# A change to a kernel

A Trainium2 kernel in raw Bass. Each change is traced through the code before it is run; then its result is given, and at the end why.

## The inputs

From the reference program:

~~~python
D_MODEL = 2048
BATCH = 1
SEQ = 256
DEPTH = 1
SSM_GROUP = 16
SSM_WIDTH = D_MODEL // 2
SSM_GROUPS = SSM_WIDTH // SSM_GROUP
SSM_STATE = 64
DT_MIN = 0.001
DT_MAX = 0.1
N_HEADS = 16
QK_NOPE = 128
QK_ROPE = 64
V_HEAD = 128
Q_LORA = 512
KV_LORA = 512
ROPE_THETA = 10000.0
BLOCK_Q = 128
N_BRANCHES = 2
GATE_WIDTH = N_BRANCHES * D_MODEL
IN_WIDTH = SSM_WIDTH + Q_LORA + KV_LORA + QK_ROPE + GATE_WIDTH
D_FF = -(-8 * D_MODEL // (3 * 256)) * 256
DEEPNORM_ALPHA = (2.0 * DEPTH) ** 0.25
DEEPNORM_BETA = (8.0 * DEPTH) ** -0.25
LN_EPS = 1e-5
RMS_EPS = 1e-6
kernel_name = "hybrid_s5_mla_gated_deepnorm"
~~~

The reference program's inputs, by name, type and shape:

~~~text
x: float32 [1, 256, 2048]
positions: int32 [1, 256]
w_in: float32 [1, 2048, 6208]
ssm_lambda_re: float32 [1, 64, 64]
ssm_lambda_im: float32 [1, 64, 64]
ssm_log_dt: float32 [1, 64]
ssm_b_re: float32 [1, 64, 64, 16]
ssm_b_im: float32 [1, 64, 64, 16]
ssm_c_re: float32 [1, 64, 16, 64]
ssm_c_im: float32 [1, 64, 16, 64]
ssm_d: float32 [1, 64, 16]
w_glu: float32 [1, 1024, 4096]
q_norm_g: float32 [1, 512]
w_uq: float32 [1, 512, 3072]
kv_norm_g: float32 [1, 512]
w_ukv: float32 [1, 512, 4096]
w_out: float32 [1, 2048, 2048]
ln1_g: float32 [1, 2048]
ln1_b: float32 [1, 2048]
w_ffn_gate: float32 [1, 2048, 5632]
w_ffn_up: float32 [1, 2048, 5632]
w_ffn_down: float32 [1, 5632, 2048]
ln2_g: float32 [1, 2048]
ln2_b: float32 [1, 2048]
~~~

## The kernel

This version passes the check below. Parts that the changes do not touch are left out, as marked.

~~~python
from contextlib import ExitStack
import numpy as np
import concourse.bass as bass
from concourse import mybir
P = 128
TOK = 256
D = 2048
SSM_W, LORA, ROPE, HEADS = 1024, 512, 64, 16
GROUP, STATE = 16, 64
D_FF = 5632
ALPHA = 2.0 ** 0.25
LN_EPS, RMS_EPS = 1e-5, 1e-6
SM_SCALE = 1.0 / (192.0 ** 0.5)
KT = D // P
FT = D_FF // P
# ... lines 16 to 18 left out
RING = 4
HG = HEADS // 4
# ... lines 21 to 23 left out
PT = PAIRS // HG
# ... lines 25 to 27 left out
HEAD_PER, HEAD_HOLE = 24, 5
GLU0 = HEAD0 + HEAD_PER * HG
GLU_PER = 4
OUT0 = GLU0 + GLU_PER * 8
OUT_PER = 8
FFN0 = OUT0 + OUT_PER * 4
FFN_PER, FFN_TURNS = 8, FT // 2
DOWN0 = FFN0 + FFN_PER * FFN_TURNS
DOWN_PER = 22
HEAD_REAL = HEAD_PER - 1
D_HEAD0 = HEAD0 - FRONT_HOLES
D_GLU0 = D_HEAD0 + HEAD_REAL * HG
D_OUT0 = D_GLU0 + 32
D_FFN0 = D_OUT0 + 32
D_DOWN0 = D_FFN0 + FFN_PER * FFN_TURNS
C_ID, C_MASK, C_T, C_ONES, C_INVF, C_HALFPI, C_RMSEPS, C_LNEPS = 0, 128, 384, 640, 768, 769, 770, 771
C_N = 772
P_CG, P_D, P_G1, P_B1 = 0, 8, 16, 32
P_N = 48
# ... lines 47 to 50 left out
NEG = -1.0e30
F32 = mybir.dt.float32
F32R = mybir.dt.float32r
I32 = mybir.dt.int32
ALU = mybir.AluOpType
ACT = mybir.ActivationFunctionType
POOL_HEAD = (10, 13, 16, 19)
DVE_HEAD = tuple(k for k in range(HEAD_PER) if k != HEAD_HOLE and k not in POOL_HEAD)
# ... lines 59 to 66 stand in the diff
DVE_HEAD_STEPS = 63
DVE_GLU_STEPS = 2
DVE_OUT_STEPS = 2
class Steps:
    def __init__(self, eng, sem):
        self.eng, self.sem, self.base, self.n = eng, sem, 0, 0
    def __call__(self, ins):
        ins.then_inc(self.sem, 1)
        self.n += 1
    def wait(self):
        self.eng.wait_ge(self.sem, self.base + self.n)
# ... lines 78 to 83 left out
def build(nc, slabs, x, pos, consts, cols, ssm, ssm_b, ssm_c, ln_rows, out):
    with ExitStack() as ctx:
        def sem(name):
            return ctx.enter_context(nc.semaphore(name))
# ... lines 88 to 95 left out
        col = at("col", o, [P, P_N]); o += 192
        stats = at("stats", o, [P, 2, 4, 6]); o += 192
        moments = at("moments", o, [P, 2, 2]); o += 32
        rstd = at("rstd", o, [P, 2]); o += 32
# ... lines 100 to 102 left out
        xT = at("xT", a0, [P, KT, 2, TOK], F32R)
        rows = at("rows", a0, [P, 2, D])
        gb = at("gb", a0 + 16384, [P, 2, D])
# ... lines 106 to 113 left out
        mixT = at("mixT", a1, [P, KT, 2, TOK], F32R)
        hT = at("hT", a1, [P, KT, 2, TOK], F32R)
        a2 = a1 + 32768
        kmat = at("kmat", a2, [P, PT, P])
        tmp = at("tmp", a2, [P, 4, TOK])
# ... lines 119 to 121 left out
        mla = at("mla", o, [P, KT, TOK])
        xrow = at("xrow", o, [P, 2, D]); o += 16384
        gate = at("gate", o, [P, KT, TOK]); o += 16384
# ... lines 125 to 146 left out
        assert o <= a3 + FT * 2 * TOK * 4 and a3 + FT * 2 * TOK * 4 + 4 * PAIRS <= nc.sbuf_usable_end
        bpar = at("bpar", a1, [P, 2, PAIRS, GROUP])
        bprod = at("bprod", a1 + 4096, [P, 4, PAIRS * GROUP])
        posi = at("posi", a2, [P, TOK], I32)
        ang = at("ang", a2 + 1024, [P, 3, TOK])
        squares = at("squares", a1 + 24576, [P, 8, TOK])
        rinv = at("rinv", a2, [P, 2, TOK])
# ... lines 154 to 160 stand in the diff
        raw_ready = [sem(f"raw_ready{s}") for s in range(RING)]
        hi_ready, lo_dve, lo_pool, slab_used = sem("hi_ready"), sem("lo_dve"), sem("lo_pool"), sem("slab_used")
        half_done, row_free = sem("half_done"), sem("row_free")
        tile_free = [sem(f"tile_free{b}") for b in range(2)]
        rope_read, glu_a_read = sem("rope_read"), sem("glu_a_read")
        in_x = [sem(f"in_x{n}") for n in range(4)]
        in_ident, in_cst, in_ssm, in_small, in_rows, in_gb = sem("in_ident"), sem("in_cst"), sem("in_ssm"), sem("in_small"), sem("in_rows"), sem("in_gb")
        out_stored = sem("out_stored")
        dve_step, act_step = sem("dve_step"), sem("act_step")
        xt_psum, xt_hi, xt_lo = sem("xt_psum"), sem("xt_hi"), sem("xt_lo")
        ssm_exp, ssm_phase, ssm_trig = sem("ssm_exp"), sem("ssm_phase"), sem("ssm_trig")
        rope_phase, rope_trig = sem("rope_phase"), sem("rope_trig")
        sq_ready, ss_psum, rms_root, c_ready, c_hi, c_lo = (sem(n) for n in (
            "sq_ready", "ss_psum", "rms_root", "c_ready", "c_hi", "c_lo"))
        phase_ready, trig_ready, bu_psum, rotated, states_ready = (
            sem(n) for n in ("phase_ready", "trig_ready", "bu_psum", "rotated", "states_ready"))
        pad_zero, u_zero, c_zero, k_zero, in_u, in_d, in_y = (sem(n) for n in (
            "pad_zero", "u_zero", "c_zero", "k_zero", "in_u", "in_d", "in_y"))
        b_base, c_base, b_powers, c_powers, wt_psum, wb_ready, k_psum, k_ready, y_psum, y_ready = (sem(n) for n in (
            "b_base", "c_base", "b_powers", "c_powers", "wt_psum", "wb_ready", "k_psum", "k_ready", "y_psum", "y_ready"))
        qk_ready, scores, max_ready, exp_done, prob_ready, pt_psum, pt_copied = (
            sem(n) for n in ("qk_ready", "scores", "max_ready", "exp_done", "prob_ready",
                             "pt_psum", "pt_copied"))
        o_psum, o_read, v_ready = sem("o_psum"), sem("o_read"), sem("v_ready")
# ... lines 185 to 192 stand in the diff
            "shift_ready", "out_normed", "out_scaled", "out_ready_pool"))
        def blocks(a):
            return a[:].rearrange("p c n (b g x) -> p c n b g x", b=STEP, g=2)
        block = ctx.enter_context(nc.Block())
        @block.sync
        def _(sy):
            def load(at_dram, s, done, count):
                sy.wait_ge(done, count)
                sy.dma_start(raw[:, s:s + 1, :], slabs[bass.ds(at_dram, 1)].rearrange("a p n -> p a n")
                             ).then_inc(raw_ready[s], 16)
            def skip(s, done, count):
                sy.wait_ge(done, count)
                sy.sem_inc(raw_ready[s], 16)
            def late(v):
                return lo_dve, v - RING - GLU0 + LO_GLU + 1
            x_v = x.rearrange("(t p) d -> p t d", p=P)
            def load_x(n):
                cut = slice(n * 512, (n + 1) * 512)
                sy.dma_start(xrow[:, :, cut], x_v[:, :, cut]).then_inc(in_x[n], 16)
            def first_slab(s):
                sy.dma_start(raw[:, s:s + 1, :], slabs[s:s + 1].rearrange("a p n -> p a n")
                             ).then_inc(raw_ready[s], 16)
            sy.dma_start(cst[:, 0:P], consts[:, 0:P]).then_inc(in_ident, 16)
# ... lines 216 to 221 left out
            sy.dma_start(sp[:, 0:3, :], ssm).then_inc(in_ssm, 16)
            sy.dma_start(cst[:, P:C_N], consts[:, P:C_N]).then_inc(in_cst, 16)
            first_slab(2)
            first_slab(3)
            load(4, 0, lo_dve, 1)
            load(5, 1, lo_dve, 2)
            sy.dma_start(bpar[:], ssm_b).then_inc(in_small, 16)
            load(6, 2, lo_dve, 3)
            sy.dma_start(cP[:], ssm_c).then_inc(in_small, 16)
            sy.dma_start(col[:], cols).then_inc(in_small, 16)
            sy.dma_start(posi[:], pos.to_broadcast([P, TOK])).then_inc(in_small, 16)
            for b in range(STEP):
                for q in range(4):
                    sy.dma_start(d4[32 * b:32 * b + 32, q, :], cols[32 * q:32 * q + 32, P_D:P_D + UT]).then_inc(in_d, 16)
            load(7, 3, lo_dve, 4)
            with sy.Fori(2, FRONT_TURNS - 1) as i:
                for k in range(FRONT_PER):
                    load(i * FRONT_PER + k, k, lo_dve, i * FRONT_PER + k - (RING - 1))
            for k in range(FRONT_PER):
                v = (FRONT_TURNS - 1) * FRONT_PER + k
                if k < FRONT_PER - FRONT_HOLES:
                    load(v, k, lo_dve, v - (RING - 1))
                else:
                    skip(k, lo_dve, v - (RING - 1))
# ... lines 246 to 249 left out
            def spread_u(n):
                if n == 0:
                    sy.wait_ge(u_zero, 2)
                    for e in range(2):
                        sy.wait_ge(tile_free[e], FREE0[e])
                for b, q in pieces(n):
                    j = (b + 1) % STEP
                    sy.dma_start(u4[32 * b:32 * b + 32, q:PAIRS:4, shift(b):shift(b) + NC],
                                 ustage[32 * q:32 * q + 32, :, j, :]).then_inc(in_u, 16)
            def gather_y(m0, m1, n):
                if n == 0:
                    sy.wait_ge(bu_psum, HG)
                    sy.wait_ge(y_ready, m1 + 1)
                for b, q in pieces(n):
                    j = (b + 1) % STEP
                    sy.dma_start(yb[32 * q:32 * q + 32, m0:m1, j, :],
                                 u4[32 * b:32 * b + 32, 4 * m0 + q:4 * m1:4, shift(b):shift(b) + NC]).then_inc(in_y, 16)
            def head_loads(i, spread=False, gather=False):
                for k in range(HEAD_PER):
                    before = k - RING - (RING if k - RING == HEAD_HOLE else 0)
                    if before < 0:
                        done, count = lo_dve, i * N_DVE + (LO_HEAD + before + 1)
                    elif before in POOL_HEAD:
                        done, count = lo_pool, i * N_POOL + (POOL_HEAD.index(before) + 1)
                    else:
                        done, count = lo_dve, i * N_DVE + (LO_HEAD + DVE_HEAD.index(before) + 1)
                    if k == HEAD_HOLE:
                        skip(k % RING, done, count)
                    else:
                        load(i * HEAD_REAL + D_HEAD0 + k - (k > HEAD_HOLE), k % RING, done, count)
                    if spread and k in U_AT:
                        spread_u(U_AT.index(k))
                    if gather and k in Y_AT:
                        gather_y(0, UT - 2, Y_AT.index(k))
            head_loads(0, spread=True)
            with sy.Fori(1, HG - 1) as i:
                head_loads(i)
            head_loads(HG - 1, gather=True)
            def rows_in(i):
                sy.wait_ge(slab_used, GLU0)
                sy.dma_start(rows[:, :, bass.ds(i * 512, 512)],
                             x_v[:, :, bass.ds(i * 512, 512)]).then_inc(in_rows, 16)
            for k in range(8):
                load(D_GLU0 + k, k % RING, *late(GLU0 + k))
# ... lines 294 to 297 left out
            with sy.Fori(2, 4) as i:
                for k in range(4):
                    load(i * 4 + D_GLU0 + k, k, *late(i * 4 + GLU0 + k))
                rows_in(i)
            with sy.Fori(0, 4) as i:
                for k in range(4):
                    load(i * 4 + (D_GLU0 + 16) + k, k, *late(i * 4 + (GLU0 + 16) + k))
                sy.dma_start(gb[:, :, bass.ds(i * 512, 512)],
                             ln_rows[0:1, :, bass.ds(i * 512, 512)].to_broadcast([P, 2, 512])).then_inc(in_gb, 16)
            with sy.Fori(0, 8) as i:
# ... lines 308 to 329 stand in the diff
            for t, (c0, c1, c2) in enumerate(OUT_CUT):
                sy.wait_ge(out_ready, 2 * t + 1)
                store(t, c0, c1)
                if t == 0:
                    sy.wait_ge(out_ready, 2)
                    store(0, c1, c2)
                sy.wait_ge(out_ready_pool, t + 1)
                store(t, c2, D)
            sy.wait_ge(out_ready, 4)
            store(1, c1, c2)
            sy.wait_ge(out_stored, 6 * 16)
        def low_part(eng, unit, v, s, done, empty_after=0):
# ... lines 342 to 352 stand in the diff
                nc.gpsimd.memset(u4[:, :, c:c + 1], 0.0).then_inc(u_zero, 1)
            nc.gpsimd.memset(ca[:], 0.0).then_inc(c_zero, 1)
            nc.gpsimd.memset(wpad[:], 0.0).then_inc(pad_zero, 1)
            for i in range(HG):
                if i:
                    po.wait_ge(y_psum, i)
# ... lines 359 to 378 stand in the diff
                po.wait_ge(out_normed, t + 1)
                nc.gpsimd.tensor_tensor(rows[:, t, c2:], rows[:, t, c2:], gb[:, 0, c2:], ALU.mult).then_inc(out_scaled, 1)
                po.wait_ge(out_scaled, t + 1)
                nc.gpsimd.tensor_tensor(rows[:, t, c2:], rows[:, t, c2:], gb[:, 1, c2:], ALU.add).then_inc(out_ready_pool, 1)
        @block.scalar
        def _(ac):
            st = Steps(ac, act_step)
            def high(i, start, per, k, hole=(), empty=0):
                if k % per in hole:
                    return
                s = (start + k) % RING
                v = i * per + (start + k)
                if isinstance(i, int) and i == 0 and start + k < RING:
                    ac.wait_ge(raw_ready[s], 16)
                else:
                    ac.wait_ge(raw_ready[s], i * (16 * per // RING) + 16 * ((start + k) // RING + 1))
                    ac.wait_ge(slab_used, v - (RING - 1))
                while (k + 1 + empty) % per in hole:
                    empty += 1
                nc.scalar.activation(whi[:, s, :], raw[:, s, :], ACT.Copy).then_inc(hi_ready, 1 + empty)
            for k in range(8):
# ... lines 400 to 402 left out
                if k == 3:
                    high(0, 0, FRONT_PER, 0)
            for k in (1, 2, 3):
                high(0, 0, FRONT_PER, k)
# ... lines 407 to 409 left out
            def front_copy(i, e, slot):
                ac.wait_ge(slab_used, i * 4 + 2 * e + 2)
                nc.scalar.activation(zT[:, bass.ds(slot, 1), :], ps[:, e:e + 1, 0:TOK], ACT.Copy).then_inc(tile_free[e], 1)
            def u_copy(m):
                e = (m + 1) % 2
                ac.wait_ge(slab_used, 2 * m + 20)
                nc.scalar.activation(ustage[:, m, :, :].rearrange("p j k -> p k j"),
                                     ps[:, e, 0:TOK].rearrange("p (k j) -> p k j", j=STEP), ACT.Copy).then_inc(tile_free[e], 1)
            high(0, FRONT0, FRONT_PER, RING)
            high(0, FRONT0, FRONT_PER, RING + 1)
# ... lines 420 to 422 left out
            high(0, FRONT0, FRONT_PER, RING + 2)
            ac.wait_ge(ssm_phase, 2)
            nc.scalar.activation(sp[:, 5, :], theta[:, 0:PAIRS], ACT.Sin, scale=TWO_PI).then_inc(ssm_trig, 1)
            st(nc.scalar.activation(sp[:, 6, :], theta[:, 0:PAIRS], ACT.Abs))
            st.wait()
            nc.scalar.activation(sp[:, 6, :], sp[:, 6, :], ACT.Sin, scale=-TWO_PI,
                                 bias=cst[:, C_HALFPI:C_HALFPI + 1]).then_inc(ssm_trig, 1)
            high(0, FRONT0, FRONT_PER, RING + 3)
            front_copy(0, 1, 1)
            with ac.Fori(1, 4) as i:
# ... lines 433 to 440 left out
            nc.scalar.activation(ropecs[:, 0, :], ropecs[:, 0, :], ACT.Sin, scale=-1.0,
                                 bias=cst[:, C_HALFPI:C_HALFPI + 1]).then_inc(rope_trig, 1)
# ... lines 443 to 454 left out
            for n in range(2):
                ac.wait_ge(ss_psum, n + 1)
                nc.scalar.activation(rinv[:, n, :], ps[:, SC + n, 0:TOK], ACT.Sqrt, scale=1.0 / LORA,
                                     bias=cst[:, C_RMSEPS:C_RMSEPS + 1]).then_inc(rms_root, 1)
# ... lines 459 to 477 left out
            def trig(n, part):
                if part == 0:
                    ac.wait_ge(phase_ready, n + 1)
                    nc.scalar.activation(sinT[:], cosT[:], ACT.Sin, scale=TWO_PI).then_inc(trig_ready, 1)
# ... lines 482 to 485 left out
                nc.scalar.activation(cosT[:], cosT[:], ACT.Sin, scale=-TWO_PI,
                                     bias=cst[:, C_HALFPI:C_HALFPI + 1]).then_inc(trig_ready, 1)
# ... lines 488 to 490 left out
            def y_high(m):
                ac.wait_ge(y_act, 1 if m < UT - 2 else 2)
                ac.wait_ge(y_psum, HG)
                nc.scalar.activation(yT[:, m, 0, :].rearrange("p (k j) -> p j k", j=STEP), yb[:, m], ACT.Copy).then_inc(y_hi, 1)
            def head_turn(i, last=False):
                def hp(k):
                    high(i, HEAD0, HEAD_PER, k, (HEAD_HOLE,))
                def latent(k, to, h):
                    if h % 2 == 0:
                        ac.wait_ge(half_done, i * 6 + (k + h // 2 + 1))
                    else:
                        ac.wait_ge(slab_used, i * HEAD_PER + (HEAD0 + k + h // 2 + 1))
# ... lines 503 to 509 left out
                def tanh_gate(g):
                    ac.wait_ge(slab_used, i * HEAD_PER + (HEAD0 + 10 + 2 * g))
# ... lines 512 to 514 left out
                    nc.scalar.activation(to, ps[:, g % 2:g % 2 + 1, 0:TOK], ACT.Tanh, scale=0.5).then_inc(tile_free[g % 2], 1)
# ... lines 516 to 518 left out
                def base():
                    ac.wait_ge(pad_zero, i + 1)
                    for g in range(2):
                        half = slice(64 * g, 64 * g + 64)
                        nc.scalar.activation(blocks(wpad)[half, :, :, STEP - 1, g, :],
                                             bbar[half, :, bass.ds(i * PT, PT), :], ACT.Copy).then_inc(b_base, 1)
                    ac.wait_ge(c_zero, 1)
                    for g in range(2):
                        half = slice(64 * g, 64 * g + 64)
                        nc.scalar.activation(blocks(ca)[half, :, :, STEP - 1, g, :].rearrange("p c n x -> p n c x"),
                                             cP[half, bass.ds(i * PT, PT), :, :], ACT.Copy).then_inc(c_base, 1)
# ... lines 530 to 545 left out
                def values_out():
                    for t in range(2):
                        if t == 0:
                            ac.wait_ge(half_done, i * 6 + 6)
                        else:
                            ac.wait_ge(slab_used, i * HEAD_PER + HEAD0 + 8)
# ... lines 552 to 589 left out
            with ac.Fori(0, HG - 1) as i:
                head_turn(i)
            head_turn(HG - 1, last=True)
# ... lines 593 to 595 left out
            def glu_high(i, k):
                high(i, GLU0, GLU_PER, k + RING)
            def gate_tanh(i, e):
                ac.wait_ge(slab_used, i * GLU_PER + (GLU0 + 2 * e + 2))
                nc.scalar.activation(tmpB[:, e, :], ps[:, 2 * e + 1, 0:TOK], ACT.Tanh, scale=0.5).then_inc(glu_tanh, 1)
            def mix_high(kt, e):
                ac.wait_ge(mix_sum, kt + 1)
                nc.scalar.activation(mixT[:, bass.ds(kt, 1), 0, :], tmpB[:, 4 + e:5 + e, :], ACT.Copy, scale=0.5).then_inc(mix_hi, 1)
            def glu_turn(i, first):
                if not first:
# ... lines 606 to 614 left out
            with ac.Fori(1, 8) as i:
                glu_turn(i, False)
            mix_high(KT - 1, 1)
            def norm_root(t, count):
                ac.wait_ge(var_ready, count)
                nc.scalar.activation(rstd[:, t:t + 1], moments[:, t, 1:2], ACT.Sqrt, bias=cst[:, C_LNEPS:C_LNEPS + 1]
                                     ).then_inc(root_ready, 1)
            def first_root():
                nc.scalar.activation(start[:, 5:6], cst[:, C_ONES:C_ONES + 1], ACT.Sqrt)
            with ac.Fori(0, 3) as i:
                for k in range(OUT_PER):
                    high(i, OUT0, OUT_PER, k + RING)
            for k in range(RING):
                high(3, OUT0, OUT_PER, k + RING)
            first_root()
            norm_root(0, 1)
# ... lines 631 to 646 stand in the diff
                    high(i, FFN0, FFN_PER, 4 * e + 3 + RING)
                    ac.wait_ge(ffn_prod, i * 2 + e + 1)
                    nc.scalar.activation(act[:, bass.ds(i * 2 + e, 1), 0, :], tmp[:, 3:4, :], ACT.Copy).then_inc(act_hi, 1)
            ffn_turn(0, True)
            with ac.Fori(1, FFN_TURNS) as i:
                ffn_turn(i, False)
            with ac.Fori(0, DOWN_PER - 1) as i:
                for k in range(4):
                    high(i, DOWN0, 4, k + RING)
            first_root()
            for t in range(2):
# ... lines 658 to 660 left out
                nc.scalar.activation(rows[:, t, c2:], rows[:, t, c2:], ACT.Identity, bias=sm[:, t:t + 1],
                                     scale=rstd[:, t:t + 1]).then_inc(out_normed, 1)
        @block.tensor
        def _(pe):
            mm = nc.tensor.matmul
            def head_low(i, k):
                if k in POOL_HEAD:
                    pe.wait_ge(lo_pool, i * N_POOL + (POOL_HEAD.index(k) + 1))
                else:
# ... lines 670 to 677 stand in the diff
                for n, kt in enumerate(kts):
                    hi = whi[:, s, (b + n) * P:(b + n + 1) * P]
                    lo = wlo[:, s, (b + n) * P:(b + n + 1) * P]
                    mm(ps[:, bank, 0:TOK], hi, src[:, kt, 0, :], start=(first and n == 0), stop=False)
                    mm(ps[:, bank, 0:TOK], hi, src[:, kt, 1, :], start=False, stop=False)
                    ins = mm(ps[:, bank, 0:TOK], lo, src[:, kt, 0, :], start=False,
                             stop=(last and n == len(kts) - 1))
                return ins
            def feature_tile(bank, s, b, src, kts, first, last):
                for n, kt in enumerate(kts):
                    hi = whi[:, s, (b + n) * P:(b + n + 1) * P]
                    lo = wlo[:, s, (b + n) * P:(b + n + 1) * P]
                    mm(ps[:, bank, :], hi, src[:, kt].rearrange("p a t -> p (a t)"),
                       start=(first and n == 0), stop=False)
                    done = last and n == len(kts) - 1
                    ins = mm(ps[:, bank, TOK:512], lo, src[:, kt, 0, :], start=False, stop=done)
                return ins
            def row_tile(bank, s, t, src, kts, first, last):
                for n, kt in enumerate(kts):
                    hi, lo = whi[:, s, n * 512:(n + 1) * 512], wlo[:, s, n * 512:(n + 1) * 512]
                    xh, xl = src[:, kt, 0, t * P:(t + 1) * P], src[:, kt, 1, t * P:(t + 1) * P]
                    mm(ps[:, bank, :], xh, hi, start=(first and n == 0), stop=False)
# ... lines 700 to 713 left out
            def front_half(i, e, h, empty_after=0):
                pe.wait_ge(lo_dve, i * 4 + (2 * e + h + 1))
                fold_tile(e, 2 * e + h, 0, xT, range(8 * h, 8 * h + 8), h == 0, h == 1
                          ).then_inc(slab_used, 1 + empty_after)
# ... lines 718 to 729 left out
            with pe.Fori(1, 6) as i:
# ... lines 731 to 742 left out
            with pe.Fori(0, HG) as i:
# ... lines 744 to 746 left out
                def latent_tiles(k, n0, n_tiles, src0, extra=0):
# ... lines 748 to 753 left out
                    ins.then_inc(slab_used, 1 + extra)
# ... lines 755 to 820 left out
                def gate_half(n):
# ... lines 822 to 828 left out
                    ins.then_inc(slab_used, 1)
# ... lines 830 to 838 left out
                for h in range(2):
# ... lines 840 to 844 left out
                    ins.then_inc(slab_used, 1)
# ... lines 846 to 858 left out
            for half in (0, 1):
                for e in range(2):
                    if half == 0:
                        pe.wait_ge(tile_free[e], HG * HEAD_TILES + FREE0[e])
                        late_low(GLU0 + e)
# ... lines 864 to 866 left out
                    if half == 1:
                        ins.then_inc(slab_used, 1)
            def glu_tile(i, e):
                late_low(i * GLU_PER + (GLU0 + e))
                fold_tile(e, e, 0, yT, range(UT), True, True).then_inc(slab_used, 1)
            pe.wait_ge(rotated, HG + 1)
            glu_tile(0, 2)
            glu_tile(0, 3)
            with pe.Fori(1, 8) as i:
# ... lines 876 to 878 left out
            def panel(src, src_ready, n_slabs, slot0, v, low, m):
                def part(k, t):
                    if t == 0:
                        pe.wait_ge(src_ready, 2 * k + 2)
                        low(v + k)
                    if k == 0:
                        row_bank(m + t)
                    ins = row_tile(t, (slot0 + k) % RING, t, src, (2 * k, 2 * k + 1), k == 0, k == n_slabs - 1)
                    if t == 0 and k == n_slabs - 1:
                        ins.then_inc(half_done, 1)
                    if t == 1:
                        ins.then_inc(slab_used, 1)
                for k in range(n_slabs - RING):
                    part(k, 0)
                    part(k, 1)
                for t in range(2):
                    for k in range(n_slabs - RING, n_slabs):
                        part(k, t)
            pe.wait_ge(glu_a_read, KT - 1)
            pe.wait_ge(glu_tanh, KT - 1)
            with pe.Fori(0, 4) as i:
                panel(mixT, mix_lo, OUT_PER, 0, i * OUT_PER + OUT0, late_low, i * 2)
            def turn_h(k, t):
                for a in range(2):
                    ins = nc.tensor.transpose(ps[:, 2 + k % 6, a * TOK + t * P:a * TOK + (t + 1) * P],
                                              rows[:, t, (2 * k + a) * P:(2 * k + a + 1) * P], ident)
                if t == 1:
# ... lines 906 to 915 stand in the diff
                h, n = k // 8, k % 8
# ... lines 917 to 940 stand in the diff
            with pe.Fori(1, FFN_TURNS) as i:
# ... lines 942 to 948 stand in the diff
            st = Steps(ve, dve_step)
            V = nc.vector
            def front_low(v):
                low_part(ve, V, v, v % RING, lo_dve, FRONT_HOLES if v == HEAD0 - FRONT_HOLES - 1 else 0)
            for k in range(8):
                ve.wait_ge(xt_hi, k + 1)
                V.tensor_tensor(xT[:, 2 * k:2 * k + 2, 1, :], ps[:, 2 + k % 6, :].rearrange("p (a t) -> p a t", a=2),
                                xT[:, 2 * k:2 * k + 2, 0, :].bitcast(F32), ALU.subtract).then_inc(xt_lo, 1)
# ... lines 957 to 962 left out
            def s5_angle():
# ... lines 964 to 967 left out
                st(V.tensor_scalar(w[1], w[0], MAGIC, None, ALU.add)); st.wait()
                st(V.tensor_scalar(w[1], w[1], MAGIC, None, ALU.subtract)); st.wait()
                V.tensor_tensor(theta[:, 0:PAIRS], w[0], w[1], ALU.subtract).then_inc(ssm_phase, 1)
                st(V.tensor_tensor(w[2], re, re, ALU.mult))
                st(V.tensor_tensor(w[3], im, im, ALU.mult)); st.wait()
                st(V.tensor_tensor(w[2], w[2], w[3], ALU.add)); st.wait()
                st(V.reciprocal(w[2], w[2]))
            def s5_coefficient():
# ... lines 976 to 979 left out
                st(V.tensor_scalar(cs, aR, -1.0, None, ALU.add))
# ... lines 981 to 983 left out
                st(V.tensor_tensor(w[0], w[0], w[1], ALU.add))
                st(V.tensor_tensor(w[4], sn, re, ALU.mult))
                st(V.tensor_tensor(w[3], cs, im, ALU.mult)); st.wait()
                st(V.tensor_tensor(w[1], w[4], w[3], ALU.subtract))
                st(V.tensor_tensor(w[0], w[0], w[2], ALU.mult)); st.wait()
                st(V.tensor_tensor(w[1], w[1], w[2], ALU.mult))
            def s5_powers():
# ... lines 991 to 998 left out
                st(V.tensor_tensor(bR, t[0], t[1], ALU.subtract))
# ... lines 1000 to 1010 left out
                st(V.tensor_scalar(t[0], theta[:], MAGIC, None, ALU.add)); st.wait()
                st(V.tensor_scalar(t[0], t[0], MAGIC, None, ALU.subtract)); st.wait()
# ... lines 1013 to 1028 left out
            def rope_angle():
                st(V.tensor_copy(ang[:, 0, :], posi[:])); st.wait()
                st(V.tensor_scalar(ang[:, 0, :], ang[:, 0, :], cst[:, C_INVF:C_INVF + 1], None, ALU.mult)); st.wait()
                st(V.tensor_scalar(ang[:, 1, :], ang[:, 0, :], INV_2PI, MAGIC, ALU.mult, ALU.add)); st.wait()
                st(V.tensor_scalar(ang[:, 1, :], ang[:, 1, :], MAGIC, None, ALU.subtract)); st.wait()
                for part in (PI_A, PI_B, PI_C):
                    st(V.scalar_tensor_tensor(ang[:, 0, :], ang[:, 1, :], -part, ang[:, 0, :], ALU.mult, ALU.add)); st.wait()
# ... lines 1036 to 1044 left out
            ve.wait_ge(slab_used, 18)
# ... lines 1046 to 1067 left out
            for n in range(2):
                for m in range(CT * n, CT * n + CT):
                    ve.wait_ge(c_hi, m + 1)
                    V.tensor_tensor(cT[:, m, 1, :], zT[:, m, :], cT[:, m, 0, :].bitcast(F32), ALU.subtract).then_inc(c_lo, 1)
# ... lines 1072 to 1083 left out
            with ve.Fori(0, HG) as i:
# ... lines 1085 to 1118 left out
                def phases():
# ... lines 1120 to 1123 left out
                    st(V.tensor_scalar(sinT[:], cosT[:], MAGIC, None, ALU.add)); st.wait()
                    st(V.tensor_scalar(sinT[:], sinT[:], MAGIC, None, ALU.subtract)); st.wait()
                    V.tensor_tensor(cosT[:], cosT[:], sinT[:], ALU.subtract).then_inc(phase_ready, 1)
# ... lines 1127 to 1149 left out
                def turn_forward():
# ... lines 1151 to 1157 left out
                    V.tensor_tensor(xR, prod[:, 0], prod[:, 2], ALU.subtract).then_inc(states_ready, 1)
                    V.tensor_tensor(xI, states[:, 0], states[:, 1], ALU.add).then_inc(states_ready, 1)
                def y_out():
# ... lines 1161 to 1167 left out
                    for r, off in parts:
                        u_ = u4[r, bass.ds(i * PT, PT), off:off + NC]
                        V.tensor_tensor(u_, u_, of_pairs(ps[r, YP, :]), ALU.add).then_inc(y_ready, 1)
                def softmax_max(h):
# ... lines 1172 to 1175 left out
                    st(V.tensor_tensor_reduce(prob[:, P:384], ps[:, SC, P:384], cst[:, C_MASK:C_MASK + 2 * P], 1.0,
                                              NEG, ALU.add, ALU.max, sm[:, 1:2])); st.wait()
# ... lines 1178 to 1183 left out
                def rotate():
                    ve.wait_ge(half_done, i * 6 + 5)
                    ve.wait_ge(slab_used, i * HEAD_PER + (HEAD0 + 5))
# ... lines 1187 to 1203 left out
                def head_out(h):
# ... lines 1205 to 1207 left out
                    V.scalar_tensor_tensor(g_, g_, 1.0, ps[:, OP, 0:TOK], ALU.add, ALU.mult).then_inc(o_read, 1)
# ... lines 1209 to 1253 left out
            for m in range(UT):
                ve.wait_ge(y_hi, m + 1)
                V.tensor_tensor(yT[:, m, 1, :].rearrange("p (k j) -> p j k", j=STEP), yb[:, m],
                                yT[:, m, 0, :].rearrange("p (k j) -> p j k", j=STEP).bitcast(F32), ALU.subtract).then_inc(y_lo, 1)
            def mix(kt, e):
# ... lines 1259 to 1262 left out
                st(V.scalar_tensor_tensor(tmpB[:, 3:4, :], gate[:, bass.ds(kt, 1), :], 1.0, tmpB[:, 2:3, :],
                                          ALU.add, ALU.mult)); st.wait()
                V.scalar_tensor_tensor(tmpB[:, 4 + e:5 + e, :], tmpB[:, 3:4, :], 0.5, mla[:, bass.ds(kt, 1), :],
                                       ALU.mult, ALU.add).then_inc(mix_sum, 1)
# ... lines 1267 to 1271 left out
            def late_low(v, s):
                low_part(ve, V, v, s, lo_dve)
            def glu_turn(i, first):
                def glu_low(k):
                    late_low(i * GLU_PER + (GLU0 + k), k % RING)
                if not first:
                    mix(i * 2 - 1, 1)
                glu_low(2)
                if not first:
# ... lines 1281 to 1289 left out
            with ve.Fori(1, 8) as i:
# ... lines 1291 to 1293 left out
            mix(KT - 1, 1)
            late_low(OUT0 + 2, 2)
            mix_low(KT - 1, 1)
            late_low(OUT0 + 3, 3)
            def residual(n, t, m, half, v_last):
                if t == 0:
                    ve.wait_ge(half_done, half + 1)
                else:
                    ve.wait_ge(slab_used, v_last + 1)
                r_ = rows[:, t, bass.ds(n * 512, 512)]
                V.scalar_tensor_tensor(r_, r_, ALPHA, ps[:, t, :], ALU.mult, ALU.add).then_inc(row_free, 1)
                ve.wait_ge(row_free, m + (t + 3))
                st(V.bn_stats(stats[:, t, bass.ds(n, 1), :].rearrange("p a b -> p (a b)"), r_))
            def statistics(t):
                st.wait()
                V.bn_aggr(moments[:, t, :], stats[:, t, :, :].rearrange("p a b -> p (a b)")).then_inc(var_ready, 1)
            def inverse_root(t, count):
                ve.wait_ge(root_ready, count)
                st(V.reciprocal(rstd[:, t:t + 1], rstd[:, t:t + 1])); st.wait()
            ve.wait_ge(in_rows, 64)
            def out_low(i, k):
                late_low(i * OUT_PER + (OUT0 + RING + k), k % RING)
            def out_residual(i, t):
                residual(i, t, i * 2, i + 6 * HG, i * OUT_PER + OUT0 + OUT_PER - 1)
            with ve.Fori(0, 3) as i:
                st.enter(i, DVE_OUT_STEPS)
                for k in range(RING):
                    out_low(i, k)
                out_residual(i, 0)
                out_low(i, 4)
                out_low(i, 5)
                out_residual(i, 1)
                out_low(i, 6)
                out_low(i, 7)
# ... lines 1328 to 1358 stand in the diff
                    V.tensor_reduce(out_, ps[:, bank, :].rearrange("p (a t) -> p t a", a=2), mybir.AxisListType.X, ALU.add
                                    ).then_inc(row_free, 1)
                for e in range(2):
# ... lines 1362 to 1370 stand in the diff
                    lows(2)
                    tile_sum(tmp[:, 2, :], 1, v + 3)
                    lows(3)
                    ve.wait_ge(row_free, i * 4 + (12 + 2 * e))
                    ve.wait_ge(ffn_silu, n + 1)
                    V.tensor_tensor(tmp[:, 3, :], tmp[:, 1, :], tmp[:, 2, :], ALU.mult).then_inc(ffn_prod, 1)
                    ve.wait_ge(act_hi, n + 1)
# ... lines 1378 to 1387 stand in the diff
                residual(n, t, n * 2 + (8 + 2 * FT), n + 6 * HG + 4, n * DOWN_PER + DOWN0 + DOWN_PER - 1)
            for n in range(4):
                for k in range(RING, DOWN_PER):
                    down_low(n, k)
                if n < 3:
                    down_residual(n, 0)
                    down_low(n + 1, 0)
                    down_low(n + 1, 1)
# ... lines 1396 to 1398 left out
            for t in range(2):
# ... lines 1400 to 1402 left out
                if t == 0:
                    ve.wait_ge(in_gb, 80)
                V.scalar_tensor_tensor(sm[:, t:t + 1], moments[:, t, 0:1], -1.0, rstd[:, t:t + 1], ALU.mult, ALU.mult
                                       ).then_inc(shift_ready, 1)
                for c0, c1 in zip(OUT_CUT[t], OUT_CUT[t][1:]):
                    r_ = rows[:, t, c0:c1]
                    st(V.scalar_tensor_tensor(r_, r_, moments[:, t, 0:1], gb[:, 0, c0:c1], ALU.subtract, ALU.mult)); st.wait()
                    V.scalar_tensor_tensor(r_, r_, rstd[:, t:t + 1], gb[:, 1, c0:c1], ALU.mult, ALU.add).then_inc(out_ready, 1)
# ... lines 1411 to 1419 left out
def pack_slabs(w_in, w_uq, w_ukv, w_glu, w_out, w_gate, w_up, w_down):
# ... lines 1421 to 1429 left out
    for g in range(HG):
# ... lines 1431 to 1492 left out
~~~

## The check

Each version is built for the chip and then run in the instruction-level simulator with its race detector on. The run must end, and the outputs must be finite and agree with the reference within bounds. A version can fail by a data race, a semaphore race, a deadlock, NaN or inf, wrong values, a read of memory that it has not written, or a refusal by the build. The simulator fills memory that was never written with NaN and refuses most reads of bytes that still belong to an earlier tile.

## Change 1, to the kernel above

~~~diff
--- before.py
+++ after.py
@@ -59,8 +59,6 @@
 N_DVE, N_POOL = len(DVE_HEAD), len(POOL_HEAD)
 LO_HEAD = HEAD0
 LO_GLU = LO_HEAD + HG * N_DVE
-LO_FFN = LO_GLU + FFN0 - GLU0
-POOL_FFN = HG * N_POOL
 HEAD_TILES = 8
 FREE0 = (9, 8)
 U_AT, Y_AT = (4, 6, 7, 8, 9), (13, 14, 15, 16, 17)
@@ -154,7 +152,6 @@
         theta = at("theta", a3 + FT * 2 * TOK * 4, [P, PAIRS])
         ps = ctx.enter_context(nc.psum_tensor("ps", [P, 8, 512], F32))
         GEMM, BU, YP, SC, TP, OP = 0, 2, 4, 5, 6, 7
-        H_POOL = (9, 11, 13)
         OUT_CUT = ((0, 512, 1024), (0, 768, 1536))
         ident = cst[:, C_ID:C_ID + P]
         tvals = cst[:, C_T:C_T + TOK]
@@ -185,8 +182,8 @@
         y_act, y_hi, y_lo = sem("y_act"), sem("y_hi"), sem("y_lo")
         glu_tanh, mix_sum, mix_hi, mix_lo = (sem(n) for n in (
             "glu_tanh", "mix_sum", "mix_hi", "mix_lo"))
-        var_ready, root_ready, normed, h_psum, h_f32, h_hi, h_lo, h_lo_pool, h_rows = (sem(n) for n in (
-            "var_ready", "root_ready", "normed", "h_psum", "h_f32", "h_hi", "h_lo", "h_lo_pool", "h_rows"))
+        var_ready, root_ready, normed, h_psum, h_even, h_odd, h_hi, h_lo, h_rows = (sem(n) for n in (
+            "var_ready", "root_ready", "normed", "h_psum", "h_even", "h_odd", "h_hi", "h_lo", "h_rows"))
         ffn_silu, ffn_prod, act_hi, act_lo, out_ready = (sem(n) for n in (
             "ffn_silu", "ffn_prod", "act_hi", "act_lo", "out_ready"))
         shift_ready, out_normed, out_scaled, out_ready_pool = (sem(n) for n in (
@@ -308,22 +305,18 @@
                 for k in range(4):
                     load(i * 4 + D_OUT0 + k, k, *late(i * 4 + OUT0 + k))
             for k in range(RING):
-                load(D_FFN0 + k, k, *late(FFN0 + k))
+                load(D_FFN0 + (0, 2, 1, 3)[k], k, *late(FFN0 + k))
             for k in range(RING):
-                load(D_FFN0 + RING + k, k, lo_pool, POOL_FFN + k + 1)
-            for k in range(RING):
-                load(D_FFN0 + 2 * RING + k, k, lo_pool, POOL_FFN + RING + k + 1)
-            for k in range(RING):
-                load(D_FFN0 + 3 * RING + k, k, lo_dve, LO_FFN + k + 1)
-            with sy.Fori(2, FFN_TURNS) as i:
+                load(D_FFN0 + RING + k, k, *late(FFN0 + RING + k))
+            with sy.Fori(1, FFN_TURNS) as i:
                 for k in range(FFN_PER):
-                    load(i * FFN_PER + D_FFN0 + k, k % RING, lo_dve, i * FFN_PER + LO_FFN + k - 3 * RING + 1)
-            sy.wait_ge(h_rows, 4)
+                    load(i * FFN_PER + (D_FFN0 + k), k % RING, *late(i * FFN_PER + (FFN0 + k)))
+            sy.wait_ge(h_rows, 16)
             sy.dma_start(gb[:], ln_rows[1:2].rearrange("a b n -> a (b n)").to_broadcast([P, 2 * D])
                          .rearrange("p (b n) -> p b n", b=2)).then_inc(in_gb, 16)
             with sy.Fori(0, DOWN_PER) as i:
                 for k in range(4):
-                    load(i * 4 + D_DOWN0 + k, k, lo_dve, i * 4 + (DOWN0 - FFN0 + LO_FFN) + k - 3 * RING + 1)
+                    load(i * 4 + D_DOWN0 + k, k, *late(i * 4 + (DOWN0 + k)))
             out_v = out.rearrange("(t p) d -> p t d", p=P)
             def store(t, c0, c1):
                 sy.dma_start(out_v[:, t, c0:c1], rows[:, t, c0:c1]).then_inc(out_stored, 16)
@@ -342,11 +335,6 @@
             eng.wait_ge(hi_ready, v + 1)
             unit.tensor_tensor(wlo[:, s, :], raw[:, s, :], whi[:, s, :].bitcast(F32), ALU.subtract
                                ).then_inc(done, 1 + empty_after)
-        def wait_h_low(eng, k):
-            if k in H_POOL:
-                eng.wait_ge(h_lo_pool, H_POOL.index(k) + 1)
-            else:
-                eng.wait_ge(h_lo, k + 1 - sum(j < k for j in H_POOL))
         @block.gpsimd
         def _(po):
             for c in (0, NC):
@@ -359,20 +347,6 @@
                     nc.gpsimd.memset(wpad[:], 0.0).then_inc(pad_zero, 1)
                 for k in POOL_HEAD:
                     low_part(po, nc.gpsimd, i * HEAD_PER + HEAD0 + k, k % RING, lo_pool)
-            for k in range(RING):
-                low_part(po, nc.gpsimd, FFN0 + k, k, lo_pool)
-            for k in H_POOL:
-                po.wait_ge(h_hi, k + 1)
-                nc.gpsimd.tensor_tensor(hT[:, k, 1, :], tmp[:, k % 4, :], hT[:, k, 0, :].bitcast(F32), ALU.subtract
-                                        ).then_inc(h_lo_pool, 1)
-            for k in range(RING, 2 * RING):
-                low_part(po, nc.gpsimd, FFN0 + k, k % RING, lo_pool)
-            po.wait_ge(in_gb, 64)
-            for t in range(2):
-                po.wait_ge(h_psum, 8)
-                nc.gpsimd.tensor_tensor(rows[:, t, :], rows[:, t, :], gb[:, 0, :], ALU.mult).then_inc(h_rows, 1)
-                po.wait_ge(h_rows, 2 * t + 1)
-                nc.gpsimd.tensor_tensor(rows[:, t, :], rows[:, t, :], gb[:, 1, :], ALU.add).then_inc(h_rows, 1)
             po.wait_ge(in_gb, 80)
             for t in range(2):
                 c2 = OUT_CUT[t][2]
@@ -631,16 +605,27 @@
             for k in range(RING, OUT_PER):
                 high(3, OUT0, OUT_PER, k + RING)
             norm_root(1, 2)
+            def scale_odd(k):
+                ac.wait_ge(h_psum, k // 2 + 1)
+                if k >= 4:
+                    ac.wait_ge(h_lo, k - 3)
+                nc.scalar.activation(tmp[:, k % 4, :], ps[:, 2 + (k // 2) % 6, TOK:2 * TOK], ACT.Identity,
+                                     bias=col[:, P_B1 + k:P_B1 + k + 1], scale=col[:, P_G1 + k:P_G1 + k + 1]
+                                     ).then_inc(h_odd, 1)
             for k in range(KT):
-                ac.wait_ge(h_f32, k + 1)
+                if k % 2 == 0:
+                    scale_odd(k + 1)
+                    ac.wait_ge(h_even, k // 2 + 1)
+                else:
+                    ac.wait_ge(h_odd, k // 2 + 1)
                 nc.scalar.activation(hT[:, k, 0, :], tmp[:, k % 4, :], ACT.Copy).then_inc(h_hi, 1)
-                if k == 10:
-                    high(0, FFN0, FFN_PER, RING)
+                if k in (11, 13):
+                    high(0, FFN0, FFN_PER, RING + (k - 11) // 2)
             def ffn_turn(i, first):
                 for e in range(2):
                     if not (first and e == 0):
                         high(i, FFN0, FFN_PER, 4 * e + RING)
-                    high(i, FFN0, FFN_PER, 4 * e + 1 + RING)
+                        high(i, FFN0, FFN_PER, 4 * e + 1 + RING)
                     ac.wait_ge(row_free, i * 4 + 11 + 2 * e)
                     nc.scalar.activation(tmp[:, 1, :], tmp[:, 0, :], ACT.Silu).then_inc(ffn_silu, 1)
                     high(i, FFN0, FFN_PER, 4 * e + 2 + RING)
@@ -670,8 +655,6 @@
                     pe.wait_ge(lo_dve, i * N_DVE + (LO_HEAD + DVE_HEAD.index(k) + 1))
             def late_low(v):
                 pe.wait_ge(lo_dve, v + (LO_GLU - GLU0 + 1))
-            def ffn_low(v):
-                pe.wait_ge(lo_dve, v + (LO_FFN - FFN0 - 2 * RING + 1))
             def row_bank(m):
                 pe.wait_ge(row_free, m + 1)
             def fold_tile(bank, s, b, src, kts, first, last):
@@ -906,10 +889,11 @@
                     ins.then_inc(h_psum, 1)
             for t in range(2):
                 for k in range(6):
-                    pe.wait_ge(normed, 2 * t + k // 4 + 1)
+                    pe.wait_ge(normed, 4 * t + k // 2 + 1)
                     turn_h(k, t)
             for k in (6, 7):
-                pe.wait_ge(h_f32, 2 * (k - 6) + 2)
+                pe.wait_ge(h_even, k - 5)
+                pe.wait_ge(h_odd, k - 5)
                 for t in range(2):
                     turn_h(k, t)
             for k in range(KT):
@@ -917,24 +901,19 @@
                 if k == 0:
                     for e in range(2):
                         row_bank(8 + e)
-                wait_h_low(pe, k)
+                pe.wait_ge(h_lo, k + 1)
                 for e in range(2):
                     if n == 0:
-                        pe.wait_ge(lo_pool, POOL_FFN + 2 * e + h + 1)
-                    ins = feature_tile(e, 2 * e + h, n, hT, (k,), k == 0, k == KT - 1)
-                    if e == 0 and n == 7:
+                        late_low(FFN0 + 2 * h + e)
+                    ins = feature_tile(e, 2 * h + e, n, hT, (k,), k == 0, k == KT - 1)
+                    if n == 7:
                         ins.then_inc(slab_used, 1)
-                    if e == 1 and k == KT - 1:
-                        ins.then_inc(slab_used, 2)
             def ffn_tiles(i, e0):
                 for e in range(e0, 4):
                     row_bank(i * 4 + (8 + e))
                     for h in range(2):
                         k = 2 * e + h
-                        if e0:
-                            pe.wait_ge(lo_pool, POOL_FFN + k + 1)
-                        else:
-                            ffn_low(i * FFN_PER + (FFN0 + k))
+                        late_low(i * FFN_PER + (FFN0 + k))
                         feature_tile(e % 2, k % RING, 0, hT, range(8 * h, 8 * h + 8), h == 0, h == 1
                                      ).then_inc(slab_used, 1)
             ffn_tiles(0, 2)
@@ -942,7 +921,7 @@
                 ffn_tiles(i, 0)
             with pe.Fori(0, 2) as i:
                 for p in range(2):
-                    panel(act, act_lo, DOWN_PER, DOWN_PER * p, i * (2 * DOWN_PER) + DOWN0 + DOWN_PER * p, ffn_low,
+                    panel(act, act_lo, DOWN_PER, DOWN_PER * p, i * (2 * DOWN_PER) + DOWN0 + DOWN_PER * p, late_low,
                           i * 4 + (8 + 2 * FT + 2 * p))
         @block.vector
         def _(ve):
@@ -1328,31 +1307,37 @@
             st.leave(3, DVE_OUT_STEPS)
             for k in range(RING):
                 out_low(3, k)
+            def normalise_rows(t):
+                for c in range(4):
+                    r_ = rows[:, t, c * 512:(c + 1) * 512]
+                    V.tensor_scalar(r_, r_, moments[:, t, 0:1], rstd[:, t:t + 1], ALU.subtract, ALU.mult
+                                    ).then_inc(normed, 1)
             for t in range(2):
                 out_residual(3, t)
                 statistics(t)
                 inverse_root(t, 1 + t)
-                for h in range(2):
-                    r_ = rows[:, t, h * 1024:(h + 1) * 1024]
-                    V.tensor_scalar(r_, r_, moments[:, t, 0:1], rstd[:, t:t + 1], ALU.subtract, ALU.mult
-                                    ).then_inc(normed, 1)
+                normalise_rows(t)
+                late_low(FFN0 + t, t)
+            def scale_even(k):
+                ve.wait_ge(h_psum, k // 2 + 1)
+                if k >= 4:
+                    ve.wait_ge(h_lo, k - 3)
+                V.tensor_scalar(tmp[:, k % 4, :], ps[:, 2 + (k // 2) % 6, 0:TOK], col[:, P_G1 + k:P_G1 + k + 1],
+                                col[:, P_B1 + k:P_B1 + k + 1], ALU.mult, ALU.add).then_inc(h_even, 1)
             def h_low(k):
-                if k in H_POOL:
-                    return
                 ve.wait_ge(h_hi, k + 1)
                 V.tensor_tensor(hT[:, k, 1, :], tmp[:, k % 4, :], hT[:, k, 0, :].bitcast(F32), ALU.subtract).then_inc(h_lo, 1)
-            for k in range(KT):
+            scale_even(0)
+            for k in range(2, KT):
                 if k % 2 == 0:
-                    ve.wait_ge(h_psum, k // 2 + 1)
-                if k >= 4:
-                    wait_h_low(ve, k - 4)
-                V.tensor_scalar(tmp[:, k % 4, :], ps[:, 2 + (k // 2) % 6, (k % 2) * TOK:(k % 2 + 1) * TOK],
-                                col[:, P_G1 + k:P_G1 + k + 1], col[:, P_B1 + k:P_B1 + k + 1], ALU.mult, ALU.add
-                                ).then_inc(h_f32, 1)
-                if k >= 2:
-                    h_low(k - 2)
+                    scale_even(k)
+                h_low(k - 2)
+                if k in (5, 7):
+                    late_low(FFN0 + 2 + (k - 5) // 2, 2 + (k - 5) // 2)
             h_low(KT - 2)
             h_low(KT - 1)
+            for k in range(2):
+                late_low(FFN0 + RING + k, k)
             def ffn_turn(i, first):
                 def tile_sum(out_, bank, v):
                     ve.wait_ge(slab_used, v + 1)
@@ -1362,9 +1347,9 @@
                     n = i * 2 + e
                     v = i * FFN_PER + FFN0 + 4 * e
                     def lows(*ks):
-                        if first and e == 0:
-                            return
                         for k in ks:
+                            if first and e == 0 and k < 2:
+                                continue
                             late_low(i * FFN_PER + (FFN0 + RING + 4 * e + k), k)
                     lows(0, 1)
                     tile_sum(tmp[:, 0, :], 0, v + 1)
@@ -1378,10 +1363,21 @@
                     V.tensor_tensor(act[:, bass.ds(n, 1), 1, :], tmp[:, 3:4, :],
                                     act[:, bass.ds(n, 1), 0, :].bitcast(F32), ALU.subtract).then_inc(act_lo, 1)
                     ve.wait_ge(act_lo, n + 1)
+            def h_row(c):
+                cut = bass.ds(c * 256, 256)
+                r_ = rows[:, :, cut]
+                V.tensor_tensor(r_, r_, gb[:, 0:1, cut].to_broadcast([P, 2, 256]), ALU.mult).then_inc(h_rows, 1)
+                ve.wait_ge(h_rows, c * 2 + 1)
+                V.tensor_tensor(r_, r_, gb[:, 1:2, cut].to_broadcast([P, 2, 256]), ALU.add).then_inc(h_rows, 1)
             ffn_turn(0, True)
-            with ve.Fori(1, FFN_TURNS) as i:
+            ve.wait_ge(in_gb, 64)
+            ve.wait_ge(h_psum, 8)
+            with ve.Fori(1, 9) as i:
+                h_row(i - 1)
                 ffn_turn(i, False)
-            ve.wait_ge(h_rows, 4)
+            with ve.Fori(9, FFN_TURNS) as i:
+                ffn_turn(i, False)
+            ve.wait_ge(h_rows, 16)
             def down_low(n, k):
                 late_low(DOWN0 + n * DOWN_PER + k, (n * DOWN_PER + k) % RING)
             def down_residual(n, t):
~~~

### Trace

1. Hunks in order.
 - Constants: LO_FFN, POOL_FFN and H_POOL go.
 - Semaphores: h_even and h_odd replace h_f32; h_lo_pool goes.
 - Sync: FFN slabs 0..3 load in order (0,2,1,3); all FFN and down loads wait through `late`; the gb reload waits `h_rows` 16.
 - gpsimd: FFN lows, three hT lows and the rows*g+b pass are removed.
 - Scalar: new `scale_odd` reads the upper half of PSUM banks 2..7 and writes tmp; highs of FFN0+4 and FFN0+5 move to k=11 and k=13.
 - Tensor: new `normed` counts; h_even/h_odd waits; slot `2 * h + e`; one slab_used increment per e at n==7; `late_low` everywhere.
 - Vector: four normalise pieces, FFN lows, `scale_even`, `h_row` in turns 1..8.

2. Slab permutation. Does slot `2*h+e` hold the weights for (e,h)? Old slot was 2e+h. Slots 0,1,2,3 now mean (0,0),(1,0),(0,1),(1,1), whose old indices are 0,2,1,3. `(0, 2, 1, 3)[k]` gives exactly that.

3. Low counts. OUT lows end at FFN0-1. The new DVE order is FFN0 and FFN0+1 after the two normalise passes, FFN0+2 and FFN0+3 at k=5 and k=7, and FFN0+4 and FFN0+5 after h_low(15). Turn 0 e=0 skips k<2 and does FFN0+6 and FFN0+7; e=1 starts at FFN0+8. This is slab order with one increment each, so `lo_dve >= v + (LO_GLU - GLU0 + 1)` names slab v. The sync counts use v-RING in the same form. Removing LO_FFN is consistent.

4. Highs. `high(3, OUT0, OUT_PER, k + RING)` for k=4..7 gives FFN0..FFN0+3, before norm_root(1,2). These need slab_used FFN0-3..FFN0, supplied by the last out panel, whose lows DVE has already issued. At k=11, FFN0+4 waits slab_used FFN0+1; at k=13, FFN0+5 waits FFN0+2. Both increments come from PE at k=7, which needs only h_lo 8. In turn 0 e=0 the highs +0 and +1 are both skipped; e=1 issues both. Every v is issued once.

5. Can the h loop deadlock? ACT k=4: scale_odd(5) waits h_lo 2, supplied by h_low(1) at DVE k=3, needing h_hi 2 from ACT k=1. ACT then waits h_even 3; DVE k=4 runs scale_even(4) after h_lo 1. At the last pair, scale_odd(15) waits h_lo 12, from h_low(11) at DVE k=13, whose h_hi 12 comes from ACT k=11. That ACT step precedes the high that waits for PE. No cycle.

6. Transposes. Turn k reads columns 256k..256k+255, the piece k//2; `4 * t + k // 2 + 1` matches for k<6. Pairs 6 and 7 have no wait for normed 8. They wait h_even 1 or 2, incremented by DVE instructions queued behind the eighth normalise. The Trainium skill calls the VectorE queue strict FIFO; whether this order is thinner than a count is left open here. Bank reuse is closed: bank 2 is read by k=0 (h_even 1) and k=1 (h_odd 1), bank 3 by k=2 and k=3.

7. Do ACT and DVE read one bank together? `scale_even(k)` reads ps[2+(k//2)%6, 0:TOK] and `scale_odd(k+1)` reads the same bank at TOK:2*TOK. For the first pairs both wait only for the same h_psum count, and nothing orders one against the other. The Trainium skill's PSUM page states that a ScalarE read and a VectorE read on the same bank and quadrant collide, even at disjoint columns. This is a bank hazard, though whether the simulator reports two reads is not settled by the printed lines.

8. slab_used in the first FFN pair. The old code gave +1 at (k=7,e=0), +1 at (k=15,e=0) and +2 at (k=15,e=1). The new lines are
`if n == 7: ins.then_inc(slab_used, 1)` for each e. Starting from FFN0:
 - k=7, e=0: FFN0+1
 - k=7, e=1: FFN0+2
 - k=15, e=0: FFN0+3
 - k=15, e=1: FFN0+4
The total is still 4, so later turns keep their base. Slot release also fits: slots 0 and 1 are finished at k=7.

9. Who else reads that count? `tile_sum` does `ve.wait_ge(slab_used, v + 1)`, and its first call is `tile_sum(tmp[:, 0, :], 0, v + 1)` with v=FFN0. It waits for FFN0+2. Formerly that value meant bank 0 had taken k=15. Now it is met when bank 1 finishes k=7, while bank 0 still has k=8..15 to accumulate. The `tile_sum` wait was not changed.

10. Does another wait on DVE close it? Before the call, DVE has h_low(15), which waits h_hi 16, then late_low(FFN0+4) and late_low(FFN0+5), which wait hi_ready FFN0+5 and FFN0+6. The latter comes from ACT at k=13, after slab_used FFN0+2. `lows(0, 1)` is skipped for first and e==0. PE at k=15 waits h_lo 16, which h_low(15) itself supplies, so those matmuls run after it and beside the two late_lows. No wait connects `ps[:, 0, :]` being read by tensor_reduce to PE's last write there. Two low subtractions may delay DVE long enough for the right sum, but that is timing. The pair is unordered: a TensorE write and a VectorE read of the same bytes in bank 0.

11. The other tile_sum calls. Turn 0 bank 1 waits `v + 3`, meaning FFN0+4, which is after k=15 e=1. From tile pair 2 onward `ffn_tiles` increments per (e,h) in natural order, so v+2 means bank 0 complete. Only the first call is exposed.

12. h_row: c=0..7 covers 256 columns each, giving 16 increments; `c * 2 + 1` matches its own first operation. rows are read after h_psum 8 and gb after in_gb 64. The gb reload waits 16. Operands are SBUF fp32 with a broadcast, on VectorE. The gpsimd removal leaves its later wait on in_gb 80 and out_normed intact.

13. Weighing: the counts and order of loads, lows and highs hold, and no deadlock appears. The bank 0 read in the first FFN turn lost its ordering because slab_used was redistributed, and the happens-before gap exists on every schedule. The paired ACT/DVE reads of step 7 point to the same class and come earlier in time. Wrong values would be secondary. The forecast is an unordered PSUM access.

Verdict before the run: it fails with a data race (chance of passing: 4 in 100).

### Result

The version failed with a data race.

~~~text
PsumBankConflict: PSUM bank conflict (core 0): Activation READ(ps) and the earlier DVE READ(ps) both use PSUM bank 2, partitions 0-31, and nothing orders them: the earlier instruction is DVE instruction #787 and engine Activation is only synchronized with DVE instructions through #782.
Prior Instruction I-5905 : DVE TensorScalarPtr wait:S[h_psum]>=1 out=[dt.float32@tmp_72_set:[[1024, 128], [1, 256]]] in=[dt.float32@ps_set+1024:[[4096, 128], [1, 256]], dt.float32@col_53_set+16:[[48, 128], [1, 1]], dt.float32@col_53_set+32:[[48, 128], [1, 1]]] op0=AluOpType.mult reverse0=False op1=AluOpType.add reverse1=False apply_transpose=False is_tensor_scalar_addr=False is_scalar_tensor_tensor=False is_tensor_tensor_scan=False negate_second_output=False  update:S[h_even]++1
Current Instruction I-1884 : ACT Activation wait:S[h_psum]>=1 out=[dt.float32@tmp_72_set+256:[[1024, 128], [1, 256]]] in=[dt.float32@ps_set+1280:[[4096, 128], [1, 256]], dt.float32@col_53_set+33:[[48, 128], [1, 1]], dt.float32@col_53_set+17:[[48, 128], [1, 1]], 0] func=ActivationFunctionType.Identity  update:S[h_odd]++1
~~~

## Trying a fix

Step 7 found it: DVE #787 is scale_even(0), Activation I-1884 is scale_odd(1); both wait only h_psum 1, and Activation knows DVE only through #782. Waiting h_even before scale_odd orders every pair. Steps 8 to 10's bank 0 read and step 6's missing normed 8 are also mended.

~~~diff
--- before.py
+++ after.py
@@ -615,6 +615,6 @@
             for k in range(KT):
                 if k % 2 == 0:
+                    ac.wait_ge(h_even, k // 2 + 1)
                     scale_odd(k + 1)
-                    ac.wait_ge(h_even, k // 2 + 1)
                 else:
                     ac.wait_ge(h_odd, k // 2 + 1)
@@ -893,4 +893,5 @@
                     turn_h(k, t)
             for k in (6, 7):
+                pe.wait_ge(normed, 8)
                 pe.wait_ge(h_even, k - 5)
                 pe.wait_ge(h_odd, k - 5)
@@ -1353,5 +1354,5 @@
                             late_low(i * FFN_PER + (FFN0 + RING + 4 * e + k), k)
                     lows(0, 1)
-                    tile_sum(tmp[:, 0, :], 0, v + 1)
+                    tile_sum(tmp[:, 0, :], 0, v + (2 if first and e == 0 else 1))
                     lows(2)
                     tile_sum(tmp[:, 2, :], 1, v + 3)
~~~

The ScalarE read of each pair now follows the VectorE read, banks 2 and 3 included on reuse. No cycle arises: scale_even(k) needs only highs through k-3, which ScalarE issued earlier. The first bank 0 sum waits for FFN0+3, given at k=15, e=0; its lows stand earlier. normed reaches 8 before scale_even(0). The remaining risk is a fault in h_row or in left-out lines that the first message hid. Chance of passing: 84 in 100.

The patched version passed the check.

The run confirms that the patched version, not run on a chip, passes with the three edits together; none was tested alone. The swap and the later `tile_sum` count cure the faults. The swap gives up the overlap of the two half reads in each bank and keeps the split between engines. The try's "needs only highs through k-3" leaves out `h_psum`: through the transposes of pairs 6 and 7, scale_even(12) and scale_even(14) also need h_odd 1 and 2, which ScalarE issued earlier too, so there is still no cycle. `pe.wait_ge(normed, 8)` replaces reliance on VectorE queue order with a count; the run does not show whether it was needed.

## Why change 1 failed

The deciding rule, from the message and the Trainium skill's PSUM page, goes by bank and quadrant, reads included; disjoint columns do not help. Before the change DVE alone did these scale reads. For bank 0 the rule is that a reader of an accumulation waits for its last matmul. The old increments, at k=7 and k=15 with e=0, made FFN0+2 say that.

A chip would be exposed too: the skill measured ScalarE-read with VectorE-read in one bank and quadrant raising `PSUM_COLLISION` and returning wrong data. Whether these two short reads overlap in time on a chip is not run.

The trace in hindsight. The forecast of an unordered PSUM access was right. Step 7 decided it: it named the exact pair of reads. Its doubt whether "the simulator reports two reads" is settled: it does. Step 13 named the bank 0 gap first; the run stopped at the scale reads.

Steps 8 to 10 name a second fault, which the failing run did not report. In the patched version the first `tile_sum` waits for FFN0+3, but no run showed that fault by itself.

Step 6 asks whether the order for pairs 6 and 7 is "thinner than a count"; the patched version adds the count.

To carry over. When PSUM evacuation is split between VectorE and ScalarE, check by bank and quadrant, not by columns, that the two reads never share one without a semaphore between them. When increments of a shared counter are moved, recheck every wait on its intermediate values.
